# A change to a kernel

A Trainium2 kernel in raw Bass. Each change is traced through the code before it is run; then its result is given, and at the end why.

## The inputs

From the reference program:

~~~python
D_MODEL = 1024
BATCH = 1
SEQ = 256
DEPTH = 1
DEC_BATCH = 8
DEC_SEQ = 16
PAST_LEN = 512
CHUNK = 64
Q_BLOCK = 128
TOK_BLOCK = 128
EPS = 1e-6
H_A = 8
KVH_A = 2
GRP_A = H_A // KVH_A
DH_A = 64
H_IDX = 8
D_IDX = 64
TOPK_MAX = 256
H_B = 4
DK_B = 64
DV_B = 128
ROT_BASE = 10000.0
W_A = H_A * DH_A
W_B = H_B * DV_B
D_MIX = W_A + W_B
SPLIT_SIZES = (H_A * DH_A, KVH_A * DH_A, KVH_A * DH_A, H_IDX * D_IDX, D_IDX, H_IDX,
               H_B * DK_B, H_B * DK_B, H_B * DV_B, W_B)
D_IN = H_A * DH_A + 2 * KVH_A * DH_A + H_IDX * D_IDX + D_IDX + H_IDX + 2 * H_B * DK_B + H_B * DV_B + W_B
N_KEYS = 128
N_EXPERTS = N_KEYS * N_KEYS
PEER_HEADS = 8
PEER_TOPK = 16
D_PKEY = 256
D_PHALF = D_PKEY // 2
kernel_name = 'hybrid_dsa_retention_peer_stream_step'
_drawn_inputs = setup_inputs
def setup_inputs(seed: int = 0) -> dict:
    key = jax.random.key(seed)
    ks = jax.random.split(key, 16)
    def nrm(k, shape, s):
        return jax.random.normal(k, shape, jnp.float32) * s
    return {
        'x_prompt': nrm(ks[0], (BATCH, SEQ, D_MODEL), 1.0),
        'x_sample': nrm(ks[1], (DEC_BATCH, DEC_SEQ, D_MODEL), 1.0),
        'cache_attn_k': nrm(ks[2], (DEPTH, DEC_BATCH, PAST_LEN, KVH_A, DH_A), 1.0),
        'cache_attn_v': nrm(ks[3], (DEPTH, DEC_BATCH, PAST_LEN, KVH_A, DH_A), 1.0),
        'cache_idx_k': nrm(ks[4], (DEPTH, DEC_BATCH, PAST_LEN, D_IDX), 1.0),
        'state_retention': nrm(ks[5], (DEPTH, DEC_BATCH, H_B, DK_B, DV_B), 0.5),
        'ln1_g': 1.0 + nrm(ks[6], (DEPTH, D_MODEL), 0.02),
        'w_in': nrm(ks[7], (DEPTH, D_MODEL, D_IN), D_MODEL ** -0.5),
        'w_out': nrm(ks[8], (DEPTH, D_MIX, D_MODEL), D_MIX ** -0.5),
        'ln2_g': 1.0 + nrm(ks[9], (DEPTH, D_MODEL), 0.02),
        'peer_w_query': nrm(ks[10], (DEPTH, D_MODEL, PEER_HEADS * D_PKEY), D_MODEL ** -0.5),
        'peer_keys1': nrm(ks[11], (DEPTH, N_KEYS, D_PHALF), D_PHALF ** -0.5),
        'peer_keys2': nrm(ks[12], (DEPTH, N_KEYS, D_PHALF), D_PHALF ** -0.5),
        'peer_u': nrm(ks[13], (DEPTH, N_EXPERTS, D_MODEL), D_MODEL ** -0.5),
        'peer_v': nrm(ks[14], (DEPTH, N_EXPERTS, D_MODEL), PEER_HEADS ** -0.5),
        'ln_final_g': 1.0 + nrm(ks[15], (D_MODEL,), 0.02),
    }
def setup_inputs(seed=0):
    import zlib
    import numpy as np
    out = dict(_drawn_inputs(seed))
    spreads = {}
    factors = {}
    for name, (base, spread) in spreads.items():
        noise = np.random.default_rng([zlib.crc32(name.encode()), seed]).standard_normal(out[name].shape)
        drawn = base * np.exp(spread * noise) if base else spread * noise
        out[name] = jnp.asarray(drawn.astype(out[name].dtype))
    for name, factor in factors.items():
        out[name] = (out[name] * factor).astype(out[name].dtype)
    return out
~~~

## The kernel

This version passes the check below. Parts that the changes do not touch are left out, as marked.

~~~python
from contextlib import ExitStack
import numpy as np
import concourse.bass as bass
from concourse import mybir
F32 = mybir.dt.float32
BF16 = mybir.dt.bfloat16
U32 = mybir.dt.uint32
ALU = mybir.AluOpType
ACT = mybir.ActivationFunctionType
AX = mybir.AxisListType
P = 128
D = 1024
# ... lines 13 to 65 left out
def build(nc, a, o):
    with ExitStack() as ctx:
        def sb(name, shape, dt=F32):
            return ctx.enter_context(nc.sbuf_tensor(name, shape, dt))
        def sem(name):
            return ctx.enter_context(nc.semaphore(name))
        x = sb("x", [P, TILES, D])
        ident = sb("ident", [P, P])
        ident_bf = sb("ident_bf", [P, P], BF16)
        pair = sb("pair", [P, P])
        last_ids = sb("last_ids", [P, 5], U32)
        keysT = sb("keysT", [P, 2, NK])
        ids = sb("ids", [P, RING * KP], U32)
        gates = sb("gates", [P, RING * KP])
        kd = sb("kd", [P, 2 * HB + STREAMS * HB])
        m16 = sb("m16", [P, STEPS])
        half4 = sb("half4", [P, HB])
        zdot = sb("zdot", [P, G])
        zact = sb("zact", [P, G])
        wgt = sb("wgt", [P, G])
        sumsq, ms, rstd = sb("sumsq", [P, 9]), sb("ms", [P, 9]), sb("rstd", [P, 9])
        bn6, mv = sb("bn6", [P, HB, 6]), sb("mv", [P, HB, 2])
        veps, rstd4 = sb("veps", [P, HB]), sb("rstd4", [P, HB])
        rowmax, negmax = sb("rowmax", [P, 8]), sb("negmax", [P, 8])
        esum, resum = sb("esum", [P, 8]), sb("resum", [P, 8])
        top8 = sb("top8", [P, 8])
        below, gsum, rgsum, euler = sb("below", [P, KP]), sb("gsum", [P, 1]), sb("rgsum", [P, 1]), sb("euler", [P, 1])
        rows = sb("rows", [P, G, 2 * D])
        wt = sb("wt", [P, 6, KC * 512])
        masks = sb("masks", [P, 2 * D])
        work = sb("work", [P, 4128])
        keep = sb("keep", [P, 2048])
        root, half_sum = sb("root", [P, 1]), sb("half_sum", [P, 1])
        ps = ctx.enter_context(nc.psum_tensor("ps", [P, 8, 512], F32))
        psf = ps[:, :, :].rearrange("p b n -> p (b n)")
        rowf = rows[:, :, :].rearrange("p g n -> p (g n)")
        wtf = wt[:, :, :].rearrange("p s n -> p (s n)")
# ... lines 103 to 109 stand in the diff
            if k < 0:
                return n % G, n // G + 1, n - G
            s = k % WIDE
            return s, (SWITCH // G if s < G else 0) + k // WIDE + 1, n - G if k < G else n - WIDE
        dmask_a = at(masks, 0, HB * 2 * P).rearrange("p (h i) -> p h i", h=HB)
        cs_a = at(masks, 1536, TILES * 2 * 2 * DK // 2).rearrange("p (t i q d) -> p t i q d", t=TILES, i=2, q=2)
        B = wtf[:, SLOT:3 * SLOT]
        C = wtf[:, 3 * SLOT:4 * SLOT]
        hT12 = at(B, 0, KC * 2 * P).rearrange("p (c t) -> p c t", c=KC)
        kT0 = at(B, 2048, 256).rearrange("p (s t) -> p s t", s=2)
        e8 = at(B, 2304, P)
        bar = at(B, 2432, 2 * P)
        hT0 = at(B, 2688, KC * P).rearrange("p (c t) -> p c t", c=KC)
        hnat = at(work, 0, 2 * D).rearrange("p (b n) -> p b n", b=2)
        g1b = at(work, 2048, D)
        w_kv = at(B, 3712, KC * NKV).rearrange("p (c n) -> p c n", c=KC)
        qiT0 = at(B, 3712, HI * P).rearrange("p (g h t) -> p g h t", h=HI, t=STEPS)
        WZ = 8 * 144
        relu0 = at(B, 6848, HI * P)
        score0 = at(B, 6144, P)
        bias0 = at(B, 6272, 64).bitcast(BF16)
        qaT0 = at(B, 6336, GRP * P).rearrange("p (g t) -> p g t", g=GRP)
        prob0 = at(B, 3712, 8 * P).rearrange("p (j t) -> p j t", j=8)
        probT0 = at(B, 6848, 8 * P)
        mixT0 = at(B, 4736, KC * P).rearrange("p (c t) -> p c t", c=KC)
        rot0 = at(work, 0, 512).rearrange("p (h e d) -> p h e d", h=2 * HB, e=2)
        prod0 = at(work, 512, 512)
        qT0 = at(work, 1536, 256).rearrange("p (s t) -> p s t", s=2)
        am0 = at(work, 1792, 512).rearrange("p (h i) -> p h i", h=HB)
        gs0 = at(work, 2304, 512)
        mixnat0 = at(work, 2816, 512)
        kvnat = (at(x[:, 1, :], 0, NKV), at(x[:, 1, :], NKV, NKV), at(x[:, 2, :], 0, NKV))
        kaT01 = at(x[:, 1, :], 2 * NKV, 2 * P)
        kaT2 = at(x[:, 2, :], NKV, P)
        kiw = at(x[:, 2, :], NKV + P, 2 * P)
        kiT2 = x[64:128, 2, NKV + P + 256:NKV + P + 384]
# ... lines 146 to 249 left out
        half_ms, rooted, rsd_dve = sem("half_ms"), sem("rooted"), sem("rsd_dve")
        q_held, q_moved = sem("q_held"), sem("q_moved")
        ret_out, part_sb = sem("ret_out"), sem("part_sb")
        v_landed = [sem(f"v_landed{i}") for i in range(3)]
        last_set = sem("last_set")
        y_half, half_sqd = sem("y_half"), sem("half_sqd")
        ones_set, gf_ps, gf_set = sem("ones_set"), sem("gf_ps"), sem("gf_set")
        ht_ps, ht_act, ht_dve = sem("ht_ps"), sem("ht_act"), sem("ht_dve")
        kv_ps, kv_sb, qi_ps, qi_sb, qa_ps, qa_sb = (sem(n) for n in ("kv_ps", "kv_sb", "qi_ps", "qi_sb", "qa_ps", "qa_sb"))
        vb_ps, vb_sb, qk_ps, rotated, gb_ps, gb_sb = (sem(n) for n in ("vb_ps", "vb_sb", "qk_ps", "rotated", "gb_ps", "gb_sb"))
        kt_ps, kt_sb, w_ps, wz_zero, wz_set = (sem(n) for n in ("kt_ps", "kt_sb", "w_ps", "wz_zero", "wz_set"))
        dots, relued, summed, scored, biased = (sem(n) for n in ("dots", "relued", "summed", "scored", "biased"))
        sc_ps, smax, expd, pscaled, pt_ps, pt_sb, pv_ps, pv_sb = (sem(n) for n in (
            "sc_ps", "smax", "expd", "pscaled", "pt_ps", "pt_sb", "pv_ps", "pv_sb"))
        rt_ps, rt_sb, s_ps, s_masked, kdec = (sem(n) for n in ("rt_ps", "rt_sb", "s_ps", "s_masked", "kdec"))
        o_ps, o_norm, o_var, o_rstd, sp_ps, sp_sb, ss_ps, ss_sb = (sem(n) for n in (
            "o_ps", "o_norm", "o_var", "o_rstd", "sp_ps", "sp_sb", "ss_ps", "ss_sb"))
        q_twice, qz_zero, qz_set, qz_used, kz_set = (sem(n) for n in ("q_twice", "qz_zero", "qz_set", "qz_used", "kz_set"))
        qzb_zero, qzb_set, sel_set = sem("qzb_zero"), sem("qzb_set"), sem("sel_set")
        mt_ps, mt_sb, wout = sem("mt_ps"), sem("mt_sb"), sem("wout")
        h2t_ps, h2t_act, h2t_dve = sem("h2t_ps"), sem("h2t_act"), sem("h2t_dve")
        q_ps, q_sb, sc2_ps, topped, best_set, gexp, chosen, spread_ps, picked = (sem(n) for n in (
            "q_ps", "q_sb", "sc2_ps", "topped", "best_set", "gexp", "chosen", "spread_ps", "picked"))
        dotted, gelued, weighed, diagd, acc, y_init, y_read, y_out = (sem(n) for n in (
            "dotted", "gelued", "weighed", "diagd", "acc", "y_init", "y_read", "y_out"))
        landed = [sem(f"landed{s}") for s in range(WIDE)]
        chain = sem("dve_chain")
        DOTS, CACHE, OWN = (0, 2), 6, 14
        ATT = (0, 1, 3)
        PT = (0, 1, 5)
        H2_STAT, Y_STAT = (3, 4, 6), (5, 7, 8)
        ATT2 = 154
        Y_BANK = (6, 6, 0)
        Q_LOADS = (0, 1, 2, 3, 2, 1, 0, 3)
        HELD, MOVED = len(Q_LOADS), len(Q_LOADS) + 1
        def q_load(u):
            t, h = divmod(u, HP)
# ... lines 287 to 293 stand in the diff
            return {2: 10, 3: 24, 4: 34, 16: 232, 17: 248}.get(u, 16 * u - 34)
        def top16_at(u):
            return scores_at(u) + 3
        def gate_after(u):
            return top16_at(u) + (9 if u in FAST else 13) + (2 if u >= 16 else 0) if u > 1 else 11
        def spread_at(u):
            return {1: 6, 2: 22, 15: 228, 16: 244}.get(u, 16 * u - 10)
        q_psum, sc_psum = ps[:, 4, 0:256], ps[:, 5, 0:256]
        def spread_psum(u):
            return ps[:, 5 if u else 4, 256:256 + 2 * KP]
        def own(u):
            return slice(u % RING * KP, (u % RING + 1) * KP)
        class Clock:
            now = -1
            def until(self, n):
                while self.now < n:
                    yield
            def tick(self, n, *gens):
                self.now = n
                for gen in gens:
                    next(gen, None)
        block = ctx.enter_context(nc.Block())
        @block.sync
        def _(sp):
            sp.dma_start(x[:, 0, :], a["x"][0]).then_inc(x_in[0], 16)
            sp.dma_start(g1b, a["ln1_g"].partition_broadcast(P)).then_inc(g1_in, 16)
            sp.dma_start(ident[:], a["ident"]).then_inc(ident_in, 16)
            sp.dma_start(w_kv.rearrange("p c n -> p (c n)"), a["w_kv"]).then_inc(w_in["kv"], 16)
            sp.dma_start(x[:, 1, :], a["x"][1]).then_inc(x_in[1], 16)
            sp.dma_start(at(rowf, 0, SLOT), a["w_qi"]).then_inc(w_in["qi"], 16)
            sp.dma_start(x[:, 2, :], a["x"][2]).then_inc(x_in[2], 16)
            for name, dst in (("e8", e8), ("bar", bar), ("pair", pair[:]), ("m16", m16[:]),
                              ("iota", at(work, 4096, 32)), ("kd", kd[:]), ("cs", at(masks, 1536, 384)), ("dmask", at(masks, 0, 1024))):
                sp.dma_start(dst, a[name]).then_inc(small_in, 16)
            sp.dma_start(wt[:, 0, :], a["w_qa"]).then_inc(w_in["qa"], 16)
            for i, name in ((4, "qkb"), (3, "vb"), (5, "gb")):
                sp.dma_start(wt[:, i, :], a["w_" + name]).then_inc(w_in[name], 16)
# ... lines 331 to 334 left out
            def load_q(k):
                if k == 1:
                    sp.wait_ge(qa_ps, 3)
                elif 0 < k < 7:
                    sp.wait_ge(q_ps, [u for u in range(UNITS) if q_load(u) < k][-1] + 1)
# ... lines 340 to 397 left out
            sp.dma_start(gfb[0:1, :], a["ln_final_g"].partition_broadcast(1)).then_inc(gf_in, 16)
            sp.wait_ge(y_out, 2)
            sp.wait_ge(v_landed[2], 16)
            for t in range(2):
                sp.dma_start(o["y"][t], x[:, t, :]).then_inc(y_done, 16)
            sp.wait_ge(y_out, 3)
            sp.dma_start(o["y"][2][:, 512:D], x[:, 2, 512:D]).then_inc(y_done, 16)
            sp.wait_ge(sp_out, 16)
            sp.wait_ge(ss_out, 16)
            sp.wait_ge(y_done, 16 * 4)
        @block.gpsimd
        def _(pool):
            def take_rstd(n):
                pool.wait_ge(msd, n + 1)
                pool.tensor_tensor(rstd[:, n:n + 1], ms[:, n:n + 1], half4[:, 0:1], ALU.pow).then_inc(rsd, 1)
            def group_rstd(t):
                pool.wait_ge(o_var, t + 1)
                pool.tensor_tensor(rstd4[:], veps[:], half4[:], ALU.pow).then_inc(o_rstd, 1)
            pool.memset(euler[:], float(np.e))
            pool.memset(half4[:], -0.5).then_inc(half_set, 1)
            pool.wait_ge(half_set, 1)
            for n in range(TILES):
                take_rstd(n)
            pool.wait_ge(kv_ps, TILES)
            pool.memset(wz, 0.0).then_inc(wz_zero, 1)
            group_rstd(0)
            pool.wait_ge(wout, 2)
            pool.memset(wz, 0.0).then_inc(wz_zero, 1)
            take_rstd(H2_STAT[0])
            def gate_exp(u):
                pool.wait_ge(best_set, u + 1)
                pool.tensor_tensor(ebest[:, u % 2, :], euler[:, 0:1].broadcast_to([P, KP]), below[:], ALU.pow).then_inc(gexp, 1)
            gate_exp(0)
            gates_after = {gate_after(u): u for u in range(1, UNITS)}
            def gather(n):
                s, _, before = ring(n)
# ... lines 434 to 442 stand in the diff
                    pool.wait_ge(acc, before // 2 + 1)
                pool.indirect_dma_start(row[s], None, a["uv"], bass.IndirectOffsetOnAxis(
                    ap=ids[:, own(n // KP).start + n % KP:own(n // KP).start + n % KP + 1], axis=0)).then_inc(landed[s], 16)
            def gather_last():
                first = UNITS * KP - 4
                pool.wait_ge(last_set, 1)
                half = [bass.IndirectOffsetOnAxis(ap=last_ids[:, j:j + 1], axis=0) for j in range(4)]
                quarter = bass.IndirectOffsetOnAxis(ap=last_ids[:, 4:5], axis=0)
                halves = a["uv"].rearrange("n (i d) -> (n i) d", i=2)
                quarters = a["uv"].rearrange("n (i d) -> (n i) d", i=4)
                for j in range(4):
                    s, _, before = ring(first + j)
                    pool.wait_ge(acc, before // 2 + 1)
                    pool.indirect_dma_start(row[s][:, 0:D], None, halves, half[j]).then_inc(landed[s], 16)
                for j in range(3):
                    s = ring(first + j)[0]
                    pool.indirect_dma_start(row[s][:, D:2 * D], None, halves, half[j], element_offset=D).then_inc(v_landed[j // 2], 16)
                for e in range(2):
                    s = ring(first + 3)[0]
                    pool.indirect_dma_start(row[s][:, D + e * 512:D + (e + 1) * 512], None, quarters, quarter,
                                            element_offset=D + e * 512).then_inc(v_landed[1 + e], 16)
            for n in range(UNITS * KP):
                if n < UNITS * KP - 4:
                    gather(n)
                elif n == UNITS * KP - 4:
                    gather_last()
                if n in gates_after:
                    gate_exp(gates_after[n])
                if n == 49:
                    group_rstd(1)
                if n == 50:
                    pool.wait_ge(o_ps, 2)
                    pool.memset(wz, 0.0).then_inc(wz_zero, 1)
                if n == 83:
                    take_rstd(H2_STAT[1])
                if n == 103:
# ... lines 479 to 498 left out
        def _(pe):
# ... lines 500 to 525 left out
            def index_queries(t, bank, i0, i1):
                for i in range(i0, i1):
                    j, c = divmod(i, KC)
                    last = mm(ps[:, bank, j * P:(j + 1) * P], w_qi[:, c, j * P:(j + 1) * P], hT(t, c), c == 0, c == KC - 1)
                if i1 == 4 * KC:
                    last.then_inc(qi_ps, 1)
# ... lines 532 to 540 left out
            index_queries(0, 4, 0, 16)
            norm_t(1)
            index_queries(0, 4, 16, 24)
            norm_t(2)
            index_queries(0, 4, 24, 32)
# ... lines 546 to 685 left out
            def query_part(u, part):
# ... lines 687 to 709 left out
                if part == 7:
                    last.then_inc(q_ps, 1)
# ... lines 712 to 714 left out
            def query_scores(u):
                if u == 0:
                    pe.wait_ge(keys_in, 32)
                if u >= 1:
                    pe.wait_ge(topped, u)
                if u >= 2:
                    pe.wait_ge(picked, u + 1 if u - 1 in AHEAD else u)
                pe.wait_ge(q_sb, u + 1)
                for e in range(2):
                    last = mm(sc_psum[:, e * P:(e + 1) * P], qT[:, u % 2, e, :], keysT[:, e, :])
                last.then_inc(sc2_ps, 1)
# ... lines 726 to 751 left out
                    last = mm(ps[:, Y_BANK[t] + e, :], ident[:], x[:, t, e * 512:(e + 1) * 512], t > 0, False)
                last.then_inc(y_init, 1)
            def add_experts(n, stop=False):
                pe.wait_ge(diagd, n + 2)
                for e in range(2):
                    if n == UNITS * KP - 4 and e == 0:
                        pe.wait_ge(v_landed[0], 32)
                    if n == UNITS * KP - 2:
                        if e == 1:
                            last.then_inc(y_half, 1)
                        pe.wait_ge(v_landed[1 + e], 16 if e else 32)
                    for j in range(2):
                        s = ring(n + j)[0]
                        last = mm(ps[64 * j:64 * j + 64, Y_BANK[n // (HP * KP)] + e, :], diag[s], row[s][:, D + e * 512:D + (e + 1) * 512], n == 0, stop)
                last.then_inc(acc, 1)
                if UNITS * KP - 12 <= n < UNITS * KP - 4:
                    for i in range(13 if n == UNITS * KP - 6 else 5):
                        mm(ps[:, 6, :], ident_bf[:], ident_bf[:].rearrange("p (g t) -> p g t", g=1).broadcast_to([P, 4, P]))
            mm(ps[:, 2, 0:P], e8[64:64 + HI, :], kiw[64:64 + HI, P:2 * P]).then_inc(w_ps, 1)
            h2_t0(0)
            index_queries(1, 6, 0, 3)
            h2_t0(1)
            index_queries(1, 6, 3, 7)
            query(0)
            index_queries(1, 6, 7, 9)
            query_scores(0)
            index_queries(1, 6, 9, 32)
            pe.wait_ge(gb_sb, 1)
            index_queries(2, 7, 0, 4)
            pe.wait_ge(qi_sb, 2)
            pe.wait_ge(wz_set, 2)
            dots_1(0)
            dots_1(1)
            dots_1(2)
            sums_1(0)
            spread_first()
            dots_1(3)
# ... lines 789 to 798 stand in the diff
            add_experts(2)
            pe.wait_ge(scored, 2)
            later_qa(2)
            later_qa(3)
            add_experts(4)
            clock = Clock()
            until = clock.until
            def next_queries():
                for u in range(2, UNITS):
                    yield from until(q_at(u))
                    for part in range(8):
                        query_part(u, part)
                        if part == 7 or part == 3 and u > 3 or part % 2 and u not in HURRIED:
                            yield
            def next_scores():
                for u in range(2, UNITS):
                    yield from until(scores_at(u))
                    query_scores(u)
            def next_spreads():
                for u in range(1, UNITS):
                    yield from until(spread_at(u))
                    spread_out(u)
            PROJECTIONS = ((16, "qkb", 1, 3), (26, "vb", 1, 3), (32, "vb", 2, 2),
                           (36, "gb", 1, 3), (42, "qkb", 2, 2), (48, "gb", 2, 3))
            def projections():
                for start, name, t, bank in PROJECTIONS:
                    yield from until(start)
                    w, s = {"qkb": (w_qkb, qk_ps), "vb": (w_vb, vb_ps), "gb": (w_gb, gb_ps)}[name]
                    if start == 16:
                        pe.wait_ge(expd, 3)
                    if start == 26:
                        pe.wait_ge(rotated, 2)
                    if start == 32:
                        pe.wait_ge(pv_sb, 3)
                    if start == 36:
                        pe.wait_ge(vb_sb, 2)
                    if start == 42:
# ... lines 836 to 940 left out
            def states_2():
                pe.wait_ge(kz_set, 4)
# ... lines 943 to 971 left out
                mm(ps[:, 3 * (b % 2), :], qiT2[r, b, :, :], cki[r, b // 2, :]).then_inc(dots, 1)
            def sums_2(b):
                if b == 0:
                    pe.wait_ge(wz_set, 3)
                pe.wait_ge(relued, CACHE + b + 1)
                mm(ps[:, 2, :], wz[:, b * P:(b + 1) * P], relu2[:, b % 2, :], b == 0, b == 7).then_inc(summed, 1)
            def scores_2(b):
                if b == 0:
                    pe.wait_ge(biased, 3)
                    pe.wait_ge(mt_sb, 3)
                    pe.wait_ge(ss_sb, HB)
                    pe.wait_ge(qzb_set, 2)
                    pe.wait_ge(sel_set, 1)
                else:
                    pe.wait_ge(expd, ATT[2] + b)
                pe.wait_ge(ckv_in[b % 4], 32 * (b // 4 + 1))
                lhs = qzb[:, b, :, :, :]
                mm(ps[:, 0, :], lhs, ckv[b % 4][:, 0:PAST], True, False)
                mm(ps[:, 0, :], selb[:, b, :, :], bias2[:, 0:512], False, True)
                mm(ps[:, 1, 0:P], lhs, kaT2, True, False)
                mm(ps[:, 1, 0:P], selb[:, b, :, :], bias2[:, 512:640], False, True).then_inc(sc_ps, 1)
            def prob_t2(b):
                pe.wait_ge(pscaled, ATT[2] + b + 1)
                if b >= 1:
                    pe.wait_ge(pv_sb, ATT[2] + b)
                for c in range(5):
                    last = tr(psf[:, 1024 + c * P:1024 + (c + 1) * P], prob2[:, b % 2, c * P:(c + 1) * P])
                last.then_inc(pt_ps, 1)
            def values_2(b):
                pe.wait_ge(pt_sb, PT[2] + b + 1)
                for c in range(5):
                    lhs = ckv[b % 4][:, PAST + c * P:PAST + (c + 1) * P] if c < 4 else kvnat[2][:, P:2 * P]
                    last = mm(ps[:, 3, P:2 * P], lhs, probT2[:, c * P:(c + 1) * P], c == 0, c == 4)
                last.then_inc(pv_ps, 1)
            def attention_1():
                yield from until(6)
# ... lines 1008 to 1014 stand in the diff
                yield from until(22)
                values_1(0)
                prob_t1(1)
                yield from until(26)
                values_1(1)
            def twice_1():
                for i in range(4):
                    yield from until(84 + 4 * i)
                    pe.wait_ge(x1_done, 4)
                    if i > 0:
                        pe.wait_ge(h2r_set, i)
                    twice(1, i, 1)
            def index_2():
                yield from until(54)
                pe.wait_ge(rotated, 3)
                mm(ps[:, 2, 0:P], e8[64:64 + HI, :], wT2).then_inc(w_ps, 1)
                for b in range(0, STREAMS, 2):
                    yield from until(70 if b == 4 else 56 + 3 * b)
                    if b > 0:
                        sums_2(b - 2)
                        sums_2(b - 1)
                    dots_2(b)
                    dots_2(b + 1)
                yield from until(80)
                sums_2(6)
                sums_2(7)
                yield from until(84)
                own_dots_2()
                yield from until(88)
                own_sums_2()
            def background():
                yield from attention_1()
                yield from retention_1()
                yield from until(56)
                yield from later_out(1, 3)
            def later_background():
                yield from until(78)
                h2_t(1)
                yield from until(94)
                pe.wait_ge(ret_in, 16)
                pe.wait_ge(relued, OWN + 2)
# ... lines 1056 to 1062 stand in the diff
                yield
                yield from retention_out_2(1)
                yield from until(138)
                yield from states_2()
                for b in range(STREAMS):
                    yield from until(ATT2 + 6 * b)
                    scores_2(b)
                    if b > 0:
                        prob_t2(b - 1)
                        yield from until(ATT2 + 6 * b + 4)
                        values_2(b - 1)
                yield from until(ATT2 + 6 * STREAMS)
                prob_t2(STREAMS - 1)
                yield from until(ATT2 + 6 * STREAMS + 4)
                values_2(STREAMS - 1)
                yield from until(ATT2 + 54)
                yield from later_out(2, 8)
                yield from until(ATT2 + 68)
                h2_t(2)
                yield from until(ATT2 + 74)
                pe.wait_ge(h2t_act, 3)
                pe.wait_ge(h2t_dve, 3)
                twice(2, 0, 0)
                twice(2, 1, 1)
                yield
                twice(2, 2, 2)
                twice(2, 3, 3)
                yield from until(242)
                pe.wait_ge(h2r_set, 8)
                pe.wait_ge(ones_set, 1)
                pe.wait_ge(gf_in, 16)
                for e in range(2):
                    last = mm(ps[:, 2 + e, :], ones, gfb[0:1, e * 512:(e + 1) * 512])
                last.then_inc(gf_ps, 1)
            gens = (next_spreads(), next_scores(), next_queries(), background(), later_background(), index_2(), twice_1(), projections())
            for n in range(0, UNITS * KP, 2):
                if n > 0 and n % (HP * KP) == 0:
# ... lines 1100 to 1104 left out
        def _(act):
# ... lines 1106 to 1127 left out
            def index_queries(t, dst, bank):
                act.wait_ge(qi_ps, t + 1)
                for e in range(2):
                    ins = copy(dst[:, :, e::2, :].rearrange("p g j t -> p j g t"),
                               ps[64 * e:64 * e + 64, bank, :].rearrange("p (j g t) -> p j g t", j=4, g=8))
                return ins
            index_queries(0, qiT0[0:64, :, :, :], 4).then_inc(qi_sb, 1)
# ... lines 1135 to 1159 left out
            def h2_take(t):
# ... lines 1161 to 1163 left out
                if t > 0:
                    act.wait_ge(q_ps, t * HP)
                copy(h2T[:, 0:4, :], bank4(0)).then_inc(h2t_act, 1)
            def take_q(u):
                act.wait_ge(q_ps, u + 1)
                if u >= 2:
                    act.wait_ge(sc2_ps, u - 1)
                copy(qT[:, u % 2, :, :], q_psum.rearrange("p (e t) -> p e t", e=2)).then_inc(q_sb, 1)
            def later_qi():
                index_queries(2, qiT2[64:128, :, :, :], 7)
                for e in range(2):
                    ins = copy(qiT2[0:64, 0::2, e::2, :].rearrange("p g j t -> p j g t"),
                               ps[64 * e:64 * e + 64, 7, :].rearrange("p (j g t) -> p j g t", j=4, g=8)[:, :, 0::2, :])
                ins.then_inc(qi_sb, 1)
            def relu_1(b):
                act.wait_ge(dots, DOTS[1] + b + 1)
                if b >= 2:
                    act.wait_ge(summed, DOTS[1] + b - 1)
                A(relu1[:, b % 2, :], ps[:, (1, 2, 0, 1)[b], :], ACT.Relu).then_inc(relued, 1)
            def twice(t, i, bank):
                act.wait_ge(dup_ps, 4 * t + i - 3)
                copy(h2r[t][:, i // 2, i % 2 * 512:(i % 2 + 1) * 512], ps[:, bank, :]).then_inc(h2r_set, 1)
            def later_qa(b):
                act.wait_ge(qa_ps, b + 2)
                for t in range(2):
                    ins = copy(qaT[t + 1][:, 2 * b:2 * b + 2, :],
                               ps[:, 3 * b, :].rearrange("p (j t s) -> p t j s", j=2, t=2)[:, t, :, :])
                ins.then_inc(qa_sb, 1)
            def exps_1(c):
                act.wait_ge(smax, ATT[1] + c + 1)
                banks = ((1, 2), (0, 3))[c]
                for j in range(4):
                    ins = A(prob1[:, c, j, :], ps[:, banks[j // 2], j % 2 * 256:(j % 2 + 1) * 256], ACT.Exp,
                            bias=negmax[:, 4 * c + j:4 * c + j + 1], scale=DH ** -0.5, accum_out=esum[:, 4 * c + j:4 * c + j + 1])
                ins.then_inc(expd, 1)
            act.wait_ge(x1_done, 2)
            square(H2_STAT[0], x[:, 0, :], h2T.rearrange("p c t -> p (c t)"))
            h2_take(0)
            take_q(0)
            index_queries(1, qiT1[0:64, :, :, :], 6).then_inc(qi_sb, 1)
            relu_1(0)
# ... lines 1205 to 1212 stand in the diff
                s = ring(n)[0]
                act.wait_ge(dotted, n + 1)
                A(zacts[s], zdots[s], ACT.Gelu).then_inc(gelued, 1)
                act.wait_ge(gelued, n + 1)
                g = own(n // KP).start + n % KP
                A(wgts[s], zacts[s], ACT.Copy, scale=gates[:, g:g + 1]).then_inc(weighed, 1)
                act.wait_ge(weighed, n + 1)
                A(diag[s], pair[:, 0:64], ACT.Copy, scale=wgts[s]).then_inc(diagd, 1)
            def next_queries():
                for u in range(2, UNITS):
                    yield from until(take_at(u))
                    take_q(u)
            def natural():
                for start, dst, t, bank, s, done, func in ((34, vb, 1, 3, vb_ps, vb_sb, ACT.Copy), (39, vb, 2, 2, vb_ps, vb_sb, ACT.Copy),
                                                           (45, gs, 1, 3, gb_ps, gb_sb, ACT.Silu), (57, gs, 2, 3, gb_ps, gb_sb, ACT.Silu)):
                    yield from until(start)
                    act.wait_ge(s, t + 1)
                    A(dst[t], ps[:, bank, :], func).then_inc(done, 1)
            def prob_t1(c):
                for half, bank in enumerate((1, 2) if c == 0 else (0, 2)):
                    act.wait_ge(pt_ps, PT[1] + 2 * c + half + 1)
                    copy(probT1[:, half, :, :], bank4(bank)).then_inc(pt_sb, 1)
            def values_1(c):
                act.wait_ge(pv_ps, ATT[1] + c + 1)
                copy(mixT[:, 2 * c:2 * c + 2, :], ps[:, 1 + c, 0:256].rearrange("p (g t) -> p g t", g=2)).then_inc(pv_sb, 1)
            def mix_take(t):
                act.wait_ge(mt_ps, t + 1)
                copy(mixT[:, 4:8, :], bank4(0)).then_inc(mt_sb, 1)
            def own_relu_2(b):
                act.wait_ge(dots, OWN + b + 1)
                act.wait_ge(summed, CACHE + STREAMS)
                A(relu2[:, b, :], ps[:, 3 * b, :], ACT.Relu).then_inc(relued, 1)
            def relu_2(b):
                act.wait_ge(dots, CACHE + b + 1)
                if b >= 2:
                    act.wait_ge(summed, CACHE + b - 1)
# ... lines 1249 to 1267 left out
            def background():
# ... lines 1269 to 1289 left out
                mix_take(1)
                for b in range(STREAMS):
                    if b == 6:
                        yield from until(73)
                        act.wait_ge(x1_done, 4)
                        square(H2_STAT[1], x[:, 1, :], h2)
                    yield from until(59 + 6 * (b // 2) + b % 2 + (2 if b in (4, 5) else 0))
                    relu_2(b)
                yield from until(82)
                h2_take(1)
                yield from until(87)
                own_relu_2(0)
                twice(1, 0, 1)
                yield
                own_relu_2(1)
                for i in range(1, 4):
                    yield from until(87 + 4 * i)
                    twice(1, i, 1)
                yield from until(97)
                act.wait_ge(qmask_ps, 1)
                copy(at(B, 3712, 512), ps[:, 3, :]).then_inc(qmask_set, 1)
                yield from until(100)
                act.wait_ge(rotated, 3)
                act.wait_ge(summed, CACHE + STREAMS)
                for b in range(2):
                    copy(rotq2[:, :, b, :, :], rot[2][:, 0:HB, :, :]).then_inc(q_twice, 1)
                yield from until(105)
                act.wait_ge(rt_ps, 3)
                copy(qTd, bank4(0)).then_inc(rt_sb, 1)
                act.wait_ge(rt_ps, 4)
                copy(kTs, ps[:, 1, 0:256].rearrange("p (s t) -> p s t", s=2)).then_inc(rt_sb, 1)
                yield from until(118)
                act.wait_ge(qz_used, HB)
                act.wait_ge(rotated, 3)
                for q in range(4):
                    for e in range(2):
                        for h in range(HB):
# ... lines 1327 to 1336 stand in the diff
                    act.wait_ge(ret_out, e + 1)
                    act.wait_ge(sp_out, 16)
                    copy(out_part2[e], ps[:, 1 + e, :]).then_inc(part_sb, 1)
                    for part in (2 * e, 2 * e + 1):
                        yield
                        if part == 0:
                            act.wait_ge(q_in[0], 16 * 5)
                        for c in (2 * part, 2 * part + 1):
                            ins = copy(moved_q(c), w_q(4)[:, c, :])
                        ins.then_inc(q_moved, 1)
                yield from until(147)
                act.wait_ge(qzb_zero, 1)
                for k in range(KVH):
                    r = slice(64 * k, 64 * k + 64)
                    copy(qzb[r, :, k, :, :], qaT[2][r, :, :].rearrange("p g (b t) -> p b g t", b=STREAMS)).then_inc(qzb_set, 1)
                    yield
                copy(selb, ident_bf[:].rearrange("p (b a t) -> p b a t", b=STREAMS, a=1).broadcast_to(
                    [P, STREAMS, 8, STEPS])).then_inc(sel_set, 1)
                for b in range(STREAMS):
                    yield from until(ATT2 + 5 + 6 * b)
                    exp_2(b)
                    if b > 0:
                        yield from until(ATT2 + 7 + 6 * b)
                        values_2(b - 1)
                    yield from until(ATT2 + 10 + 6 * b)
                    prob_t2(b)
                yield from until(ATT2 + 13 + 6 * (STREAMS - 1))
                values_2(STREAMS - 1)
                yield from until(ATT2 + 61)
                act.wait_ge(x1_done, 6)
                square(H2_STAT[2], x[:, 2, :], h2)
                yield from until(ATT2 + 71)
                h2_take(2)
                for i in range(4):
                    yield from until(ATT2 + 78 + i)
                    twice(2, i, i)
                yield from until(247)
# ... lines 1374 to 1425 left out
        def _(dve):
            V = nc.vector
            count = {}
            def then(ins, s=chain):
                key = s.name
                count[key] = count.get(key, 0) + 1
                ins.then_inc(s, 1)
                dve.wait_ge(s, count[key])
            def across(ins, s=chain):
                key = s.name
                count[key] = n = count.get(key, 0) + 1
# ... lines 1437 to 1439 left out
            def post(ins, s):
                key = s.name
                count[key] = count.get(key, 0) + 1
# ... lines 1443 to 1529 left out
            def h2_take(t):
# ... lines 1531 to 1533 left out
                if t > 0:
                    dve.wait_ge(q_ps, t * HP)
# ... lines 1536 to 1736 left out
                dve.wait_ge(w_ps, 3)
                dve.wait_ge(wz_zero, 3)
                set_weights(wz)
                yield from until(64)
                add_mix(1, 0)
                yield from until(72)
                add_mix(1, 1)
                yield from until(75)
                mean_square(H2_STAT[1])
                yield from until(78)
                normed(h2, H2_STAT[1], 1, g2b, hready)
                yield from until(82)
                h2_take(1)
            def retention_2():
                yield from until(107)
                dve.wait_ge(qz_zero, 1)
                dve.wait_ge(qmask_set, 1)
                dve.wait_ge(dmask_set, 1)
                dve.wait_ge(rt_sb, 3)
                def set_qz(h):
                    if h >= 2:
                        dve.wait_ge(qz_used, h - 1)
                    then(V.tensor_tensor(qz[:, h % 2, :].rearrange("p (q n) -> p q n", q=4)[:, :, 0:2 * STEPS],
                                         qTd[:, h, :].rearrange("p (q n) -> p q n", q=4),
                                         qmask[:, h, :].rearrange("p (q n) -> p q n", q=4), ALU.mult), qz_set)
                set_qz(0)
                set_qz(1)
                yield from until(110)
                dve.wait_ge(s_ps, 3)
                for e in range(2):
                    ins = V.tensor_tensor(am2[:, e::2, :], ps[:, 2 + e, 0:2 * P].rearrange("p (h i) -> p h i", h=2),
                                          dmask_s[:, e::2, :], ALU.mult)
                then(ins, s_masked)
                yield from until(114)
                set_qz(2)
                set_qz(3)
# ... lines 1773 to 1779 stand in the diff
                for h in range(HB):
                    V.scalar_tensor_tensor(s0[:, :, h, :], s0[:, :, h, :], float(np.exp(STEPS * LG[h])),
                                           ps[:, 0:4, h * P:(h + 1) * P], ALU.mult, ALU.add).then_inc(ss_sb, 1)
                    if h == 1:
                        yield
            def index_2():
                yield from until(83)
                dve.wait_ge(summed, CACHE + STREAMS)
                then(V.tensor_copy(score2[:, 0:512], ps[:, 2, :]), scored)
                yield from until(92)
                dve.wait_ge(summed, OWN + 2)
                then(V.tensor_tensor(score2[:, 512:640], ps[:, 2, 0:P], bar[:, P:2 * P], ALU.add), scored)
                yield
                for r in range(0, TOPK[2], 8):
                    if r == 72:
                        yield from until(129)
                    if r == 120:
                        yield from until(145)
                    for part in range(2):
                        yield from score_round(score2, r, TOPK[2], part)
                set_bias(bias2, score2)
            def attend_2():
                for b in range(STREAMS):
                    yield from until(ATT2 + 4 + 6 * b)
                    yield from row_max(ATT[2] + b, [psf[:, 0:640].rearrange("p (j n) -> p j n", j=1)], 0, 1)
                    yield from until(ATT2 + 7 + 6 * b)
                    yield from scale_probs(ATT[2] + b, prob2[:, b % 2:b % 2 + 1, :], 0, 1)
                yield from until(ATT2 + 58)
                add_mix(2, 0)
                yield from until(ATT2 + 60)
                add_mix(2, 1)
                yield from until(ATT2 + 63)
                mean_square(H2_STAT[2])
                yield from until(ATT2 + 67)
                normed(h2, H2_STAT[2], 2, g2b, hready)
                yield from until(ATT2 + 71)
# ... lines 1816 to 1893 left out
    ins = {k: nc.dram_tensor(f"in_{k}", v.shape, mybir.dt.from_np(v.dtype), kind="ExternalInput").ap()
           for k, v in arrays.items()}
# ... lines 1896 to 1909 left out
~~~

## The check

Each version is built for the chip and then run in the instruction-level simulator with its race detector on. The run must end, and the outputs must be finite and agree with the reference within bounds. A version can fail by a data race, a semaphore race, a deadlock, NaN or inf, wrong values, a read of memory that it has not written, or a refusal by the build. The simulator fills memory that was never written with NaN and refuses most reads of bytes that still belong to an earlier tile.

## Change 1, to the kernel above

~~~diff
--- before.py
+++ after.py
@@ -103,7 +103,7 @@
         SLOT = KC * 512
         def at(region, off, n):
             return region[:, off:off + n]
-        PLACE = (4, 5, 6, 7, 0, 1, 2, 3)
+        PLACE = (4, 5, 6, 7, 2, 3, 0, 1)
         row = [rows[:, place, :] for place in PLACE]
         def ring(n):
             k = n - SWITCH
@@ -287,7 +287,7 @@
             return (6, HELD, MOVED, 7)[h // 2] if t == 2 else (0, 3)[t] + h // 2
         AHEAD, HURRIED, FAST = (1, 2, 15, 16), (2, 3, 7, 8, 11, 12, 16), (2, 3, 16, 17, 18)
         def q_at(u):
-            return {2: 8, 3: 10, 4: 20, 7: 72, 8: 88, 11: 136, 12: 148, 16: 226, 17: 230}.get(u, 16 * u - 48)
+            return {2: 8, 3: 14, 4: 22, 7: 72, 8: 88, 11: 136, 12: 148, 16: 226, 17: 230}.get(u, 16 * u - 48)
         def take_at(u):
             return q_at(u) + (3 if u == 2 else 5 if u in HURRIED else 11)
         def scores_at(u):
@@ -434,9 +434,9 @@
                 if n % KP == 0:
                     pool.wait_ge(picked, n // KP + 2 if n else 1)
                 if n == 4:
+                    pool.wait_ge(q_ps, 2)
+                if n == 6:
                     pool.wait_ge(qi_ps, 3)
-                if n == 6:
-                    pool.wait_ge(q_ps, 2)
                 if SWITCH + G <= n < SWITCH + WIDE:
                     pool.wait_ge(wout, 2 * TILES)
                 elif n >= G:
@@ -789,10 +789,11 @@
             sums_1(1)
             sums_1(2)
             sums_1(3)
-            index_queries(2, 7, 4, 32)
             query(1)
+            index_queries(2, 7, 4, 24)
+            query_scores(1)
+            index_queries(2, 7, 24, 32)
             later_qa(0)
-            query_scores(1)
             pe.wait_ge(qi_sb, 3)
             add_experts(0)
             later_qa(1)
@@ -1008,7 +1009,7 @@
                 scores_1(0)
                 yield from until(8)
                 scores_1(1)
-                yield from until(12)
+                yield from until(14)
                 y_start(0)
                 yield from until(18)
                 prob_t1(0)
@@ -1056,7 +1057,7 @@
                 mm(ps[:, 3, :], qtab[:, 0:P], qtab[:, P:P + 512]).then_inc(qmask_ps, 1)
                 yield from until(102)
                 yield from retention_2()
-                yield from until(126)
+                yield from until(124)
                 mix_t(2)
                 yield from until(128)
                 yield from retention_out_2(0)
@@ -1205,8 +1206,8 @@
             relu_1(1)
             relu_1(2)
             relu_1(3)
+            take_q(1)
             later_qi()
-            take_q(1)
             clock = Clock()
             until = clock.until
             def weigh(n):
@@ -1327,10 +1328,10 @@
                             col = (2 + 2 * q + e) * HB + h
                             ins = A(kz[q][:, h, e, :], rot[2][:, HB + h, :, :].rearrange("p e d -> p (e d)"), ACT.Copy,
                                     scale=kd[:, col:col + 1])
-                        if e == 1:
-                            ins.then_inc(kz_set, 1)
-                        yield
-                yield from until(128)
+                        if e == 0 or q == 3:
+                            yield
+                    ins.then_inc(kz_set, 1)
+                yield from until(126)
                 mix_take(2)
                 for e in range(2):
                     yield from until(132 + 4 * e)
@@ -1773,7 +1774,7 @@
                 yield from until(118)
                 dve.wait_ge(qz_used, HB)
                 o_stats(2, 0)
-                yield from until(123)
+                yield from until(121)
                 o_normed(2, 0)
                 yield from until(143)
                 dve.wait_ge(ss_ps, 1)
~~~

### Trace

1. The hunks, in order.
   - `PLACE`: slots 4..7 move from places 0,1,2,3 to 2,3,0,1 of `rows`.
   - `q_at`: unit 3 goes 10 to 14, unit 4 goes 20 to 22. Touches bank 4, `q_ps`, `q_sb`, and `take_at`.
   - Pool: `n == 4` waits `q_ps` 2, `n == 6` waits `qi_ps` 3.
   - PE prologue: `query(1)` first, `query_scores(1)` between two pieces of `index_queries(2, 7, ...)`. Banks 4, 5, 7.
   - `y_start(0)`: 12 to 14. Banks 6 and 7, `y_init`.
   - `mix_t(2)`: 126 to 124. `mt_ps`.
   - ACT: `take_q(1)` before `later_qi()`.
   - ACT: `kz` loop gets fewer yields and a moved `then_inc(kz_set, 1)`; `mix_take(2)` 128 to 126.
   - DVE: `o_normed(2, 0)` 123 to 121.

2. Who owns the places? `sp.dma_start(at(rowf, 0, SLOT), a["w_qi"])` writes SLOT = 8*512 = 4096 floats. One place is 2*D = 2048 floats, so `w_qi` fills places 0 and 1 exactly. Old slots 4,5 lay there behind `qi_ps` 3. Old slots 6,7 lay in places 2,3 behind `q_ps` 2, another 4096 floats, one weight slot. Units 0 and 1 both have `q_load` 0 (`0 + h // 2`), so `q_ps` 2 is the last read of load 0.

3. Do the new waits match? Gathers 4 and 5 write places 2,3 after `q_ps` 2. Gathers 6 and 7 write places 0,1 after `qi_ps` 3. The order is swapped with the places. Gather 4 no longer has `qi_ps` 3 in front of it, which matters only if places 2,3 hold something besides load 0. The declaration of `w_q` is left out; the size and the old wait both point to load 0 alone. From n = 8 on, `pool.wait_ge(acc, before // 2 + 1)` guards a slot by number: gather 12 has before = 4 and waits acc 3, the increment of `add_experts(4)`, which reads `row[4]` and `row[5]`. Both sides go through `row[s]`, so the permutation follows. Pairs stay adjacent.

4. Can `query(1)` move ahead? Its matmuls write `ps[:, 4, 0:256]`. Part of unit 0's spread sits in the same bank at 256 and up, read by VectorE. Does dropping the distance expose a PSUM collision? The Trainium skill's PSUM page makes two engines on one bank and quadrant an error even at disjoint columns. What stood between `spread_first()` and `query(1)` and is now behind it is only `index_queries(2, 7, 4, 32)`, whose printed body has matmuls and an increment, no wait. `dots_1(3)` and the sums still precede. So no ordering edge was removed; whatever waits order the pair are in the left-out lines of `query_part` or before, unchanged.

5. `query_scores(1)` waits `topped` 1 and `q_sb` 2. Unit 0's spread needs unit 0's chosen top values, and PE has already issued `spread_first()`, so `topped` 1 appears to need nothing later. For `q_sb` 2, ACT runs `relu_1(3)`, then `take_q(1)`. Had ACT kept `later_qi()` first, it would wait `qi_ps` 3, which comes only from piece 24..32, after `query_scores(1)`: a cycle. The hunk moves `take_q(1)` ahead, and it waits `q_ps` 2 from `query(1)`. `relu_1(3)` needs `dots` 6 and `summed` 4, both issued earlier. The cycle is absent.

6. `index_queries` pieces: i = 4..23, then 24..31. The matmul index 24 has j = 3, c = 0, so the split falls on a head boundary and the accumulation group of j = 3 is whole. Group j = 0 was cut at c = 4 already and resumes at c = 4. `query(1)` in between writes bank 4, not bank 7, so no `first_mm` clears bank 7. `i1 == 4 * KC` = 32 holds once, so `qi_ps` reaches 3 once. `later_qi` then gives `qi_sb` 3, awaited after it.

7. Pool against this: gather 4 needs `q_ps` 2, gather 6 needs `qi_ps` 3, and both precede `add_experts(0)` on PE with no Pool result needed for them beyond those that Pool gives before its gathers. No cycle.

8. `q_at` by hand. PE ticks are even. Unit 2 at 8 emits all parts with one yield. Unit 3 (in `HURRIED`, u not above 3) emits all eight at 14. Its take is 14 + 5 = 19, scores at 24. Unit 4 yields after parts 1,3,5,7: ticks 22, 24, 26, 28; unit 5 starts at 32. Its take is 22 + 11 = 33, scores at 34.

9. Does PE at 34 starve ACT at 33? ACT needs dots up to 33. Gather 32 has before = 24 and waits acc 13, from `add_experts(24)`, long issued. It also needs unit 2's pick, whose spread is at tick 22. Unit 2 itself has take 11 against scores 10, a tighter spacing. ACT at 19 waits `q_ps` 4 from PE tick 14. `take_q(4)` also waits `sc2_ps` 3, from scores(2) at 10. Closed.

10. SP: load 2 waits `q_ps` 4 (units 0..3), now at tick 14; unit 4 reads it at 22. It lands later, behind a wait for its load in left-out lines. Whether another load queued behind it is needed by PE between 10 and 14 is left out; the printed PE work there is scores, experts and `y_start(0)`.

11. `y_start(0)` at 14: for t = 0 its start flag is `t > 0` = False, so it adds to banks 6,7 opened by `add_experts(0)` with `n == 0`. Addition at 12 or 14 gives the same sum up to rounding, well before n = 128. The waiter on `y_init` is left out.

12. `kz` loop: now per q, e = 0 then e = 1, then `ins.then_inc(kz_set, 1)`. It runs four times, so `states_2`'s `kz_set` 4 is met. For q = 3 there is a yield at e = 1 before the increment is attached. Does the increment land on a foreign instruction? `ins` is a local of this generator and still names the last `kz` ACTIVATE; other generators and `weigh` emit without touching it. The increment is a field of that instruction and fires on its completion, after the whole q = 3 write. ACT is strict FIFO by the Trainium skill's TensorE page.

13. Ticks: q0e0 at 118; q0e1,q1e0 at 119; q1e1,q2e0 at 120; q2e1,q3e0 at 121; q3e1 at 122; resumed at 123, then until(126). All writes remain behind `act.wait_ge(qz_used, HB)`. An implicit order to DVE could be lost, if a `kz` buffer that is now written earlier shared bytes with something `o_normed` reads; the placement is left out.

14. `o_normed` 121, `mix_t` 124, `mix_take` 126 each move by two, so gaps stay 3 and 2. DVE at 121 needs Pool's third `group_rstd`, whose position is left out. With dots to 120 done, PE can finish `add_experts(118)`, acc 60, letting Pool reach about gather 127. A stall needs that call later than this. `o_stats` is at 118, so its input is in time. Bank 0 is rewritten by PE only at `mix_t`, and `mix_take` waits its `mt_ps`.

15. Weighing: no printed line gives a failure. The riskiest new access is gather 4 into places 2,3 before index queries end; it is closed by `pool.wait_ge(q_ps, 2)`. The cycle that `query_scores(1)` could form is closed by `take_q(1)` before `later_qi()`. Residual risk is in the left-out Pool position (deadlock) and aliases (race). The forecast is a pass.

Verdict before the run: it passes the check (chance of passing: 83 in 100).

### Result

The version passed the check. It also gave the right result on a Trainium2 chip.

## Why change 1 passed

A near version deadlocked:

~~~text
DeadlockException: Deadlock detected!
simulate(): machine quiescent with 64 timeline(s) still parked — deadlock:
  core 0 I-206: parked on SemWait { wait: SyncWait { sync_type: semaphore, id: 173, ant_name: Some("qi_ps"), wait_mode: sem_ge_imm, wait_value: Some(3), wait_reg: None }, receive_overhead_ns: 8 }
  core 0 I-2244: parked on SemWait { wait: SyncWait { sync_type: semaphore, id: 229, ant_name: Some("q_sb"), wait_mode: sem_ge_imm, wait_value: Some(2), wait_reg: None }, receive_overhead_ns: 29 }
[cut]
~~~

From that version to this one:

~~~diff
--- before.py
+++ after.py
@@ -1207,6 +1207,6 @@
             relu_1(2)
             relu_1(3)
+            take_q(1)
             later_qi()
-            take_q(1)
             clock = Clock()
             until = clock.until
~~~

The easiest place to break was the new PE order. `query_scores(1)` now stands before `index_queries(2, 7, 24, 32)` and waits `pe.wait_ge(q_sb, u + 1)`, which is 2. Only that last piece reaches `i1 == 4 * KC` and brings `qi_ps` to 3.

With `later_qi()` in front of `take_q(1)`, ACT waits for `qi_ps` 3 before it can raise `q_sb` to 2, while PE waits for `q_sb` 2 before it can raise `qi_ps` to 3. The near version's message shows both values: I-2244 parked on `q_sb` 2 and I-206 on `qi_ps` 3. I-2244 is likely PE's wait. I-206 is likely Pool's at `n == 6`, a victim, because the Pool block is written before PE's and ACT's after it; ACT's own wait then lies in the cut part.

Here `take_q(1)` comes first. It needs `q_ps` 2 from `query(1)`, already issued on PE, so `q_sb` reaches 2 and the last piece follows. Deciding rule, from the code and the message: a wait must not stand ahead of work that its own increment depends on.

The swapped gather waits also fit: `w_qi` fills places 0 and 1 exactly, and slots 6 and 7 now go there behind `qi_ps` 3.

The trace in hindsight. The forecast was right. Step 5 decided it: it named the cycle and the moved `take_q(1)`, as the near version's message confirms.

Step 14 is false in "Bank 0 is rewritten by PE only at `mix_t`": `dots_2` writes `ps[:, 3 * (b % 2), :]`, bank 0 for even b, and `scores_2` writes `ps[:, 0, :]`.

Steps 2 and 3 rested on the left-out place of `w_q`, step 4 on left-out waits of the bank 4 spread, step 5 on a `topped` that "appears" to suffice, step 10 on left-out load waits, step 13 on the place of `kz`, and step 14 on Pool's third `group_rstd`. The pass settles for the simulator that none of these deadlocks, races or gives wrong values there; the chip run shows a right result.

To carry over. When a consumer's wait on one engine is moved ahead of work that another engine also waits for, check that the other engine issues the awaited step before its wait for that work, and follow both semaphore counts round the loop.
